# A change to a kernel

A Trainium2 kernel in raw Bass. Each change is traced through the code before it is run; then its result is given, and at the end why.

## The inputs

From the reference program:

~~~python
D_MODEL = 1024
BATCH = 1
SEQ = 512
DEPTH = 2
GRID_W = 64
CTX_LEN = 256
N_MIXERS = 3
RMS_EPS = 1e-6
CONV_WIDTH = 3
HGRN_HEADS = 8
HGRN_HEAD_DIM = D_MODEL // HGRN_HEADS
HGRN_CHUNK = 32
S5_GROUP = 16
S5_GROUPS = D_MODEL // S5_GROUP
S5_STATE = 64
S5_MIN_STEP = 1e-3
S5_MAX_STEP = 1e-1
S5_CLIP = 1e-4
PEER_HEADS = 8
PEER_NKEYS = 128
PEER_EXPERTS = PEER_NKEYS * PEER_NKEYS
PEER_QDIM = 256
PEER_HALF = PEER_QDIM // 2
PEER_TOPK = 16
PEER_BLOCK = 128
PEER_V_SCALE = 0.5
kernel_name = 'hybrid_conv_hgrn2_s5_peer_dit'
_drawn_inputs = setup_inputs
def setup_inputs(seed: int = 0) -> dict:
    key = jax.random.key(seed)
    ks = iter(jax.random.split(key, 40))
    nrm = lambda shape, scale: scale * jax.random.normal(next(ks), shape, jnp.float32)
    n_a, n_b, n_c = (_n_layers_of(kk) for kk in range(N_MIXERS))
    D = D_MODEL
    inv = D ** -0.5
    G, P, GC = S5_GROUPS, S5_STATE, S5_GROUP
    lam_im0 = math.pi * jnp.arange(P, dtype=jnp.float32)
    return {
        'x': nrm((BATCH, SEQ, D), 1.0),
        'c': nrm((BATCH, D), 1.0),
        'ctx': nrm((BATCH, CTX_LEN, D), 1.0),
        'c_ctx': nrm((D,), 1.0),
        'ada_w': nrm((DEPTH, D, 6 * D), 0.5 * inv),
        'ada_b': nrm((DEPTH, 6 * D), 0.02),
        'norm1_g': 1.0 + nrm((DEPTH, D), 0.02),
        'norm2_g': 1.0 + nrm((DEPTH, D), 0.02),
        'conv_w_in': nrm((n_a, D, 3 * D), inv),
        'conv_k': nrm((n_a, CONV_WIDTH, D), CONV_WIDTH ** -0.5),
        'conv_w_out': nrm((n_a, D, D), inv),
        'hgrn_w_in': nrm((n_b, D, 5 * D), inv),
        'hgrn_lb': nrm((DEPTH, 2, D), 0.1),
        'hgrn_norm_g': 1.0 + nrm((n_b, D), 0.02),
        'hgrn_w_out': nrm((n_b, D, D), inv),
        's5_lambda_re': -0.5 + nrm((n_c, 2, G, P), 0.01),
        's5_lambda_im': lam_im0 + nrm((n_c, 2, G, P), 0.01),
        's5_log_step': jax.random.uniform(next(ks), (n_c, 2, G), jnp.float32, math.log(S5_MIN_STEP), math.log(S5_MAX_STEP)),
        's5_b_re': nrm((n_c, G, P, GC), (2 * GC) ** -0.5),
        's5_b_im': nrm((n_c, G, P, GC), (2 * GC) ** -0.5),
        's5_c_re': nrm((n_c, 2, G, GC, P), (2 * P) ** -0.5),
        's5_c_im': nrm((n_c, 2, G, GC, P), (2 * P) ** -0.5),
        's5_d': nrm((n_c, D), 1.0),
        's5_w_glu': nrm((n_c, D, 2 * D), inv),
        'peer_w_q': nrm((DEPTH, D, PEER_HEADS * PEER_QDIM), inv),
        'peer_keys': nrm((DEPTH, PEER_HEADS, 2, PEER_NKEYS, PEER_HALF), PEER_HALF ** -0.5),
        'peer_u': nrm((DEPTH, PEER_EXPERTS, D), inv),
        'peer_v': nrm((DEPTH, PEER_EXPERTS, D), PEER_V_SCALE),
        'final_g': 1.0 + nrm((D,), 0.02),
    }
def setup_inputs(seed=0):
    import zlib
    import numpy as np
    out = dict(_drawn_inputs(seed))
    spreads = {}
    factors = {'ctx': 8.0,
     'c_ctx': 8.0,
     'norm1_g': 2.881,
     'norm2_g': 26.456,
     'hgrn_lb': 8.0,
     'hgrn_norm_g': 42.514,
     'final_g': 2.717}
    for name, (base, spread) in spreads.items():
        noise = np.random.default_rng([zlib.crc32(name.encode()), seed]).standard_normal(out[name].shape)
        drawn = base * np.exp(spread * noise) if base else spread * noise
        out[name] = __import__('jax').numpy.asarray(drawn.astype(out[name].dtype))
    for name, factor in factors.items():
        out[name] = (out[name] * factor).astype(out[name].dtype)
    return out
~~~

## The kernel

This version passes the check below. Parts that the changes do not touch are left out, as marked.

~~~python
from contextlib import ExitStack
import concourse.bass as bass
from concourse import mybir
from concourse.alu_op_type import AluOpType as ALU
ACT = mybir.ActivationFunctionType
AX = mybir.AxisListType
F32 = mybir.dt.float32
F32R = mybir.dt.float32r
BF16 = mybir.dt.bfloat16
U32 = mybir.dt.uint32
P = 128
D = 1024
# ... lines 13 to 32 left out
LEAD = (16, 20)
# ... lines 34 to 630 left out
                        dve.wait_ge(rank, c * (5 * blocks) + 2 * blocks)
                        t.settle(dve)
                        for b in range(blocks):
                            dve.match_replace(sc[:, s, b], t8[:, s, b, 0], sc[:, s, b], LOWEST).then_inc(rank, 1)
                        dve.wait_ge(rank, c * (5 * blocks) + 3 * blocks)
                        t.settle(dve)
                        for b in range(blocks):
                            dve.max(t8[:, s, b, 1], sc[:, s, b]).then_inc(rank, 1)
                        dve.wait_ge(rank, c * (5 * blocks) + 4 * blocks)
                        t.settle(dve)
                        for b in range(blocks):
                            dve.max_index(i8[:, s, b, 1], t8[:, s, b, 1], sc[:, s, b]).then_inc(rank, 1)
                        dve.wait_ge(rank, c * (5 * blocks) + 5 * blocks)
                        dst = lambda x: x[:, :, bass.ds(c, 1), :].rearrange("p b a k -> p b (a k)")
                        dve.tensor_copy(dst(top), t8[:, s].rearrange("p b a k -> p b (a k)")).then_inc(taken_v, 1)
                        dve.tensor_copy(dst(top_i), i8[:, s].rearrange("p b a k -> p b (a k)")).then_inc(taken_v, 1)
                        dve.wait_ge(taken_v, c * 2 + 2)
                        dve.sem_inc(taken, 1)
        t.end_stage(n, RAW)
def stage_gates(t, layer, tokens, top, top_i, h_tok, idx, weight, g_dram, act_dram):
    nc = t.nc
    S = SPARSE[layer]
    blocks = tokens // P
    dense = blocks - S
    Td = dense * P
    lead = LEAD[layer]
    per = (NKEYS - lead) // dense
    GB = P // 4
    gap = per * KC // GB
    assert lead + dense * per == NKEYS and per * KC == gap * GB
    tag = f"g{layer}"
    K = TOPK
    STAGES, STAGE_G = P // STAGE_T, STAGE_T // 4
    EQ, OJ, W = 2, 2, SPLIT + 1
    dots = S * P
    moving = t.moving(Td)
    t.wide = 1
    with ExitStack() as ctx:
        sb = lambda nm, s, d=F32: ctx.enter_context(nc.sbuf_tensor(nm + tag, s, d))
        cand = sb("cand", [P, HEADS, K, K])
        pick = cand
        best = sb("best", [P, HEADS, K])
        pos = sb("pos", [P, HEADS, K], U32)
        half_u = sb("half_u", [P, 2, HEADS * K], U32)
        half = sb("half", [P, 2, HEADS * K])
        topf = sb("topf", [P, LISTS, K])
        sel = sb("sel", [P, 4, HEADS * K])
        ex = sb("ex", [P, HEADS, K])
        den = sb("den", [P, HEADS])
        gate_T = sb("gate_T", [P, 2, 2, P])
        eq_i = sb("eq_i", [P, EQ, 4, P], F32R)
        eq_j = sb("eq_j", [P, EQ, 4, P], BF16)
        oj = sb("oj", [P, OJ, 2, 4, P], F32R)
        stage = sb("stage", [P, 2, NKEYS, STAGE_T])
        act_f = sb("act_g", [P, 2, Td])
        ubuf = sb("u_rows", [P, UBUF, D])
        pre_act = sb("pre_act", [P, S, P])
        t.more = [(sb("w_hi", [P, D], F32R)[:], sb("w_lo", [P, D], F32R)[:])]
        h_row = t.psum[:, 2:4, :]
        gelu_done = t.sem("gelu_done" + tag)
        spilled = [t.sem(f"spilled{x}{tag}") for x in range(2)]
        dv, ex_in, ex_done, h_ready = (t.sem(x + tag) for x in ("dv", "ex_in", "ex_done", "h_ready"))
        sel_ready, sel_T, oh_ready, oj_ready = (t.sem(x + tag) for x in ("sel_ready", "sel_T", "oh_ready", "oj_ready"))
        g_mm, g_cp = (t.sem(x + tag) for x in ("g_mm", "g_cp"))
        stored = [t.sem(f"stored{x}{tag}") for x in range(2)]
        idx_done, u_used, pre_gelu = (t.sem(x + tag) for x in ("idx_done", "u_used", "pre_gelu"))
        u_in, u_at = t.rows_in, list(t.rows_at)
        END = NKEYS * KC
        def start(b):
            return (lead + b * per) * KC
        def at(g):
            return start(g // GB) + g % GB * gap + gap // 2
        group_at = {at(g): g for g in range(dense * GB)}
        turn_at = {start(b) - 12: b for b in range(dense)}
        order = [(lead * KC // 2, True, 0), (lead * KC - 14, False, 0)]
        for b in range(1, max(dense, S)):
            order += [(start(b - 1) + per * KC // 3 * 2 // (2 if b < dense else 1), True, b)] if b < S else []
            order += [(start(b) - 16, False, b)] if b < dense else []
        def dots_by(p):
            p0 = lead * KC // 2 + 16
# ... lines 711 to 717 stand in the diff
                bc = lambda ap, shape: ap.to_broadcast(shape)
                steps, here, dotted, turned = [0], [0], [0], [0]
                def step(ins):
                    steps[0] += 1
                    ins.then_inc(dv, 1)
                    dve.wait_ge(dv, steps[0])
                def low(c):
                    if c < NKEYS and not on_pool(c):
                        dve.wait_ge(t.lo_done, c + (t.tiles + RAW))
                        t.lo(dve, c, c % RAW, c % W)
                def dots_to(upto):
                    while dotted[0] < upto:
                        d = dotted[0]
                        s, r = d // P, d % P
                        if r == 0:
                            dve.wait_ge(h_ready, s + 1)
                        dve.wait_ge(u_in[d % UBUF], u_at[d % UBUF] + 16 * (d // UBUF + 1))
                        row = ubuf[:, d % UBUF].rearrange("p (b n) -> p b n", b=2)
                        dve.scalar_tensor_tensor(out=row, in0=row, scalar=1.0, in1=h_row, op0=ALU.mult,
                                                 op1=ALU.mult,
                                                 accum_out=pre_act[:, s, r:r + 1]).then_inc(u_used, 1)
                        dotted[0] += 1
                def sel_in(b):
                    dve.wait_ge(sel_T, b + 1)
                    if b >= 2:
                        dve.wait_ge(oj_ready, (b - 1) * GB)
                    step(dve.tensor_copy(gate_T[:, b % 2].rearrange("p c x -> p (c x)"),
                                         t.psum[:, 6 + b % 2, 2 * P:4 * P]))
                def one_hots(g):
                    b, r = g // GB, g % GB * 4
                    if g % GB == 0:
                        sel_in(b)
                    if g >= EQ:
                        dve.wait_ge(g_mm, g - EQ + 1)
                        dve.wait_ge(oj_ready, g - EQ + 1)
                    for c, eq in ((0, eq_i), (1, eq_j)):
                        x = t.psum[:, 6 + b % 2, c * P + r:c * P + r + 4]
                        last = dve.tensor_tensor(eq[:, g % EQ], bc(t.iota[:].unsqueeze(1), [P, 4, P]),
                                                 bc(x.unsqueeze(2), [P, 4, P]), ALU.is_equal)
                    last.then_inc(oh_ready, 1)
                def advance(upto):
                    while here[0] < min(upto, END):
                        p = here[0]
                        if p % KC == 0:
                            low(p // KC + 2)
                        if p + 14 in group_at:
                            one_hots(group_at[p + 14])
                        if p % 2:
                            dots_to(dots_by(p))
                        here[0] += 1
                def select(b, sparse, between):
                    tb = top[:, b].rearrange("p (h c) k -> p h c k", c=2)
                    step(dve.tensor_tensor(cand[:], bc(tb[:, :, 0, :].unsqueeze(3), [P, HEADS, K, K]),
                                           bc(tb[:, :, 1, :].unsqueeze(2), [P, HEADS, K, K]), ALU.add))
                    between()
                    flat = lambda h: cand[:, h].rearrange("p a b -> p (a b)")
                    for part in range(2):
                        o = 8 * part
                        t.settle(dve)
                        for h in range(HEADS):
                            last = dve.max(best[:, h, o:o + 8], flat(h))
                        step(last)
                        between()
                        t.settle(dve)
                        for h in range(HEADS):
                            last = dve.max_index(pos[:, h, o:o + 8], best[:, h, o:o + 8], flat(h))
                        step(last)
                        between()
                        if part == 0:
                            t.settle(dve)
                            for h in range(HEADS):
                                last = dve.match_replace(flat(h), best[:, h, 0:8], flat(h), LOWEST)
                            step(last)
                            between()
                    pf = pos[:].rearrange("p h k -> p (h k)")
                    dve.tensor_single_scalar(half_u[:, 0], pf, 4, ALU.logical_shift_right)
                    step(dve.tensor_single_scalar(half_u[:, 1], pf, 15, ALU.bitwise_and))
                    dve.tensor_copy(topf[:], top_i[:, b])
                    step(dve.tensor_copy(half[:], half_u[:]))
                    step(dve.tensor_tensor(ex[:], best[:], bc(best[:, :, 0:1], [P, HEADS, K]), ALU.subtract))
                    dve.sem_inc(ex_in, 1)
                    tf = topf[:].rearrange("p (h c) k -> p h c k", c=2)
                    if turned[0]:
                        dve.wait_ge(sel_T, turned[0])
                    for c in range(2):
                        step(dve.tensor_tensor(
                            pick[:], bc(half[:, c].rearrange("p (h k) -> p h k", k=K).unsqueeze(3), [P, HEADS, K, K]),
                            bc(t.iota[:, 0:K].unsqueeze(1).unsqueeze(1), [P, HEADS, K, K]), ALU.is_equal))
                        between()
                        step(dve.tensor_tensor(pick[:], pick[:], bc(tf[:, :, c, :].unsqueeze(2), [P, HEADS, K, K]),
                                               ALU.mult))
                        between()
# ... lines 810 to 815 stand in the diff
                    def between():
                        calls[0] += 1
                        advance(begin + (end - begin) * calls[0] // 13)
                    select(dense + b if sparse else b, sparse, between)
                    dve.wait_ge(ex_done, n + 1)
                    step(dve.tensor_reduce(den[:], ex[:], AX.X, ALU.add))
                    step(dve.reciprocal(den[:], den[:]))
                    gate = weight[:, b] if sparse else ex[:].rearrange("p h k -> p (h k)")
                    step(dve.tensor_tensor(gate.rearrange("p (h k) -> p h k", k=K), ex[:],
                                           bc(den[:].unsqueeze(2), [P, HEADS, K]), ALU.mult))
                    if sparse:
                        step(dve.scalar_tensor_tensor(out=idx[:, b], in0=sel[:, 1], scalar=float(NKEYS),
                                                      in1=sel[:, 0], op0=ALU.mult, op1=ALU.add))
                        dve.sem_inc(idx_done, 1)
                    else:
                        step(dve.tensor_copy(sel[:, 2].bitcast(F32R), gate))
                        step(dve.tensor_tensor(sel[:, 3].bitcast(F32R), gate, sel[:, 2], ALU.subtract))
                        dve.sem_inc(sel_ready, 1)
                        turned[0] += 1
                    advance(end)
                advance(END)
                dots_to(dots)
                for s in range(S):
                    dve.wait_ge(pre_gelu, s + 1)
                    step(dve.tensor_tensor(weight[:, s], weight[:, s], pre_act[:, s], ALU.mult))
            @block.tensor
            def _(pe):
                def turn(b):
                    pe.wait_ge(sel_ready, b + 1)
                    if b >= 2:
                        pe.wait_ge(oh_ready, (b - 1) * GB)
                    for c in range(4):
                        last = pe.transpose(t.psum[:, 6 + b % 2, c * P:(c + 1) * P], sel[:, c], t.ident[:])
                    last.then_inc(sel_T, 1)
                def group(g):
                    pe.wait_ge(oj_ready, g + 1)
                    if g >= 2:
                        pe.wait_ge(g_cp, g - 1)
                    for j in range(4):
                        for x in range(2):
                            last = pe.matmul(t.psum[:, 4 + g % 2, j * P:(j + 1) * P], eq_i[:, g % EQ, j],
                                             oj[:, g % OJ, x, j], start=(x == 0), stop=(x == 1))
                    last.then_inc(g_mm, 1)
                for c in range(NKEYS):
                    for k in range(KC):
                        p = c * KC + k
                        if p in turn_at:
                            turn(turn_at[p])
                        if p in group_at:
                            group(group_at[p])
                        t.product(pe, c, c % SPLIT, moving, [k], c % W)
            @block.scalar
            def _(act):
                for x in range(2):
                    act.sem_inc(stored[x], 16)
                    act.sem_inc(spilled[x], 16)
                def ahead(c):
                    t.wait_product(act, c)
                    if c + W < NKEYS:
                        t.hi(act, c + W, (c + W) % RAW, c % W, (c + W) // RAW)
                    act.wait_ge(spilled[c % 2], 16 * (c // 2 + 1))
                    act.activation(act_f[:, c % 2], t.acc(c % SPLIT, Td), ACT.Gelu).then_inc(gelu_done, 1)
                    act.wait_ge(gelu_done, c + 1)
                    act.sem_inc(t.acc_free[c % SPLIT], 1)
                def scale_group(g):
                    act.wait_ge(oh_ready, g + 1)
                    if g >= OJ:
                        act.wait_ge(g_mm, g - OJ + 1)
                    b, r = g // GB, g % GB * 4
                    for j in range(4):
                        for x in range(2):
                            last = act.activation(oj[:, g % OJ, x, j], eq_j[:, g % EQ, j], ACT.Copy,
                                                  scale=gate_T[:, b % 2, x, r + j:r + j + 1])
                    last.then_inc(oj_ready, 1)
                def store_group(g):
                    s, x = g // STAGE_G, g % STAGE_G
                    if x == 0:
                        act.wait_ge(stored[s % 2], 16 * (s // 2 + 1))
                    act.wait_ge(g_mm, g + 1)
                    act.activation(stage[:, s % 2, :, 4 * x:4 * x + 4],
# ... lines 896 to 928 left out
            def _(pool):
                rows = t.a[f"peer_u_rows{layer}"].rearrange("j i d -> (j i) d")
                asked = 0
                for c in range(NKEYS):
# ... lines 933 to 936 left out
                    if c * KC < lead * KC // 2 + 8:
# ... lines 938 to 979 left out
def stage_experts(t, layer, tokens, idx, weight, g_dram, act_dram):
# ... lines 981 to 988 left out
    with ExitStack() as ctx:
# ... lines 990 to 1001 left out
        with nc.Block() as block:
# ... lines 1003 to 1088 left out
            def _(dve):
# ... lines 1090 to 1096 left out
                def low(c, x):
                    dve.wait_ge(ahi_done, c + 1)
                    dve.tensor_tensor(a_lo[:, x % 2], act_f[:, x], a_hi[:, x % 2].bitcast(F32),
                                      ALU.subtract).then_inc(alo_done, 1)
# ... lines 1101 to 1108 left out
                def quad(q, more):
                    for i in range(QUAD):
# ... lines 1111 to 1116 left out
                        if nxt:
                            low(c + 1, (i + 1) % A)
# ... lines 1119 to 1122 left out
                low(0, 0)
# ... lines 1124 to 1569 left out
~~~

## The check

Each version is built for the chip and then run in the instruction-level simulator with its race detector on. The run must end, and the outputs must be finite and agree with the reference within bounds. A version can fail by a data race, a semaphore race, a deadlock, NaN or inf, wrong values, a read of memory that it has not written, or a refusal by the build. The simulator fills memory that was never written with NaN and refuses most reads of bytes that still belong to an earlier tile.

## Change 1, to the kernel above

~~~diff
--- before.py
+++ after.py
@@ -711,7 +711,7 @@
             return max(0, min(dots, dots * (p - p0) // (END - 16 - p0)))
         turn_h = [next(p for p in range(END) if dots_by(p) >= P * s) for s in range(1, S)]
         def on_pool(c):
-            return c < lead or c % 2
+            return c < 0
         with nc.Block() as block:
             @block.vector
             def _(dve):
@@ -810,6 +810,7 @@
                         step(dve.tensor_reduce(sel[:, c].rearrange("p (h k) -> p h k", k=K), pick[:], AX.X, ALU.add))
                         between()
                     return sparse
+                low(0)
                 low(1)
                 for n, (end, sparse, b) in enumerate(order):
                     begin, calls = here[0], [0]
~~~

### Trace

1. Hunk 1: `on_pool(c)` returns `c < 0`, false for every c in 0..127. It controls which engine runs `t.lo`, touching the low weight slots `c % W`, raw slots `c % RAW` and semaphore `t.lo_done`. Hunk 2: `low(0)` is added on the vector queue before `low(1)`, touching raw slot 0, W slot 0 and `lo_done`.

2. Is each tile split exactly once? The vector calls are `low(0)`, `low(1)`, then `low(p // KC + 2)` whenever `p % KC == 0`. KC is D/P = 8, consistent with `(p b n)` rows of 1024. Trips: p = 0 gives 2, p = 8 gives 3, p = 512 gives 66, p = 1000 gives 127, p = 1008 gives 128, which `c < NKEYS` stops. Tiles 0..127 appear once, in order. `advance(END)` reaches the last one. The pool's use of `on_pool` lies in lines 933 to 936, left out. If it is the guard that complements `low`, the pool does none, and the count is 128 as before.

3. Can the waits on `lo_done` be met? `dve.wait_ge(t.lo_done, c + (t.tiles + RAW))` for c = 0 asks only for what earlier stages and credits supplied. For c = 1 it asks for one more, given by `low(0)` earlier on the same queue. For c = 127 it asks for 127 more. Before, `low(1)` did nothing since 1 < lead, and the pool had tile 0; omitting `low(0)` would have stopped tile 1. The added line closes that. All of this stage's increments now come from one engine, each issued after a wait for its predecessor, so no new ambiguity arises.

4. Could the vector engine wait for a high half that needs the vector engine itself? ScalarE issues `t.hi(act, c + W, ...)` after `t.wait_product(act, c)`. Tile c on the vector queue is called at position 8(c-2) and can need product c-W. `W = SPLIT + 1` is at least 2 for any positive SPLIT. With W = 2, tile 15 at position 104 needs product 13, positions 104 to 111, whose low half was issued earlier.

5. Does a turn or a group block that product? For lead 16, `order` has ends 64 and 114. `select` calls `between` 1 + 3 + 2 + 6 = 12 times, so before the dense `sel_ready` the position is 64 + 50*12//13 = 110. The largest tile asked for is 15. The turn stands at 128 - 12 = 116, after product 13. For lead 20: begin 80, end 146, position 80 + 66*12//13 = 140; the last tile is 136/8 + 2 = 19, needing product 17 (136 to 143), while the turn stands at 148. Groups need `one_hots` at p - 14; the vector position 8(c-2) has passed everything that product c-2, ending at 8(c-2)+7, demands. Both chains advance.

6. Does the exponential close a cycle? The vector queue waits `ex_done` after reaching 64*12//13 = 59 in the first select, having issued tile 9; `ex_in` rises after six calls, at 64*6//13 = 29, having issued tile 5. With W = 2 tile 5 needs product 3 and `ahead(3)`. The ScalarE placement of its exponential is among the lines left out. An ex_in wait before that call would block; one placed near its order end would not. The printed code gives no such early placement, so this remains an uncertainty.

7. Can low data be overwritten early? A vector low for tile c writes slot `c % W`; the high write to that tile is itself after product c-W by `wait_product`. Whether `t.lo` waits for that high half is in its unseen body, but the same call already serves even tiles from lead on the vector queue, covering all residues when W is odd. The operation subtracts an F32R high half from the raw tile; VectorE is allowed SBUF reads and writes, and no pool-only feature is involved.

8. Does the pool's faster run disturb the gathers? `dots_to` waits `u_in` for each ring slot and increments `u_used` after the read. The pool's matching waits are in lines left out. If the pool waits on `u_used` before it refills a slot, the loss of its `lo_done` wait takes away no ordering that `ubuf` needs. `h_ready` likewise keeps its explicit wait.

9. Neighbours: `low(0)` is the first work of this vector block, before `cand` is written; it shares no scratch with `select`. Interleaved lows inside `between` follow a `step`, whose `dv` wait has completed the preceding result. The arithmetic is the same subtraction on another engine, so values should hold.

10. Weighing: coverage, semaphore counts and the PE dependencies close. The riskiest new access is the vector low in the lead, closed by `low(0)` and the ordered `lo_done` wait. The remaining risk is a hang through the unseen exponential placement. The forecast is a pass, with more load on the vector queue.

Verdict before the run: it passes the check (chance of passing: 80 in 100).

### Result

The version passed the check. It also gave the right result on a Trainium2 chip.

## Why change 1 passed

A near version deadlocked:

~~~text
DeadlockException: Deadlock detected!
simulate(): machine quiescent with 5 timeline(s) still parked — deadlock:
  Core 0: DVE waits for PL, PL waits for DVE.
  The program has branches, so an instruction said to be still to come may never run.
  Core 0: DVE is stuck at I-3996 (EventSemaphore, just before kernel.py:102): w_lo_done (Sem113) is 52 and must be >= 53. PL I-16988 (TensorTensor, kernel.py:102) would add 1, but comes 1145 instructions after I-13161, where PL is stuck; 301 more instructions would add to it.
[cut]
~~~

From that version to this one:

~~~diff
--- before.py
+++ after.py
@@ -811,4 +811,5 @@
                         between()
                     return sparse
+                low(0)
                 low(1)
                 for n, (end, sparse, b) in enumerate(order):
~~~

The easiest place to break is the first low half. After `return c < 0`, the guard `not on_pool(c)` holds for every tile, so the vector queue asks for all of them. Its loop `low(p // KC + 2)` starts at tile 2, and `low(1)` adds tile 1. Tile 0 has no caller unless `low(0)` is written.

Each call first waits for `c + (t.tiles + RAW)`, so tile 1 needs one increment more than tile 0. The near version lacks `low(0)`. Its DVE is parked with `w_lo_done` at 52, needing 53. That fits `low(1)` as the stage's first vector wait, with `t.tiles + RAW` at 52 (likely; the message does not name the call). The one increment that the message names as still to come is on PL, 1145 instructions beyond the one where PL itself waits for DVE; it counts 301 more without naming their engine. No increment can come from tile 0.

With `low(0)` first, the count goes up once per tile in order, through tile 127. In the kernel before the change `low(1)` did nothing, because tile 1 was below `lead` and `on_pool` was true. Likely the pool made tiles 0 and 1 there, though those lines are left out. The rule, that a counted wait needs every predecessor produced, comes from the code; the message confirms the shortfall of one. The version passed the simulator and, separately, gave the right result on the chip.

The trace in hindsight. The forecast was right. Steps 2 and 3 decided it: they found that `low(0)` supplies the missing tile and that tile 1 would stop without it.

Step 9 is false in "Interleaved lows inside `between` follow a `step`". Inside one `advance`, a low can also follow `one_hots` or `dots_to`, and in `advance(END)` many positions run without a step between them. The conclusion does not need that claim.

Steps 6 to 8 rested on left-out lines: the place of the exponential, the body of `t.lo` and the pool's waits. Step 2 took the pool's guard and KC on assumption. Step 5 traced only the first turn of each lead. The result settles the doubt of step 6: no such hang occurred in this build.

To carry over. When counted work moves between engines, list the tiles that the new engine's calls really cover, the prologue included, and check that the first wait's count is reached without a tile that nobody now makes.
